# A change to a kernel

A Trainium2 kernel in raw Bass. Each change is traced through the code before it is run; then its result is given, and at the end why.

## The inputs

From the reference program:

~~~python
D_MODEL = 1024
BATCH = 1
SEQ = 256
DEPTH = 1
HEAD_DIM = 64
ROPE_DIM = HEAD_DIM // 4
ROPE_THETA = 500000.0
DIFF_HEADS = 4
DIFF_V_DIM = 2 * HEAD_DIM
NSA_HEADS = 8
NSA_KV_HEADS = 2
NSA_GROUP = NSA_HEADS // NSA_KV_HEADS
N_BRANCH = 3
CMP_BLOCK = 32
CMP_STRIDE = 16
CMP_HIDDEN = 4 * HEAD_DIM
SEL_BLOCK = 64
SEL_TOP_N = 16
WINDOW = 512
D_FF = 2816
Q_BLOCK = 128
SEL_Q_CHUNK = 64
MIX_WIDTH = DIFF_HEADS * DIFF_V_DIM + NSA_HEADS * HEAD_DIM
IN_SIZES = (DIFF_HEADS * 2 * HEAD_DIM, DIFF_HEADS * 2 * HEAD_DIM, DIFF_HEADS * DIFF_V_DIM,
            NSA_HEADS * HEAD_DIM) + (NSA_KV_HEADS * HEAD_DIM,) * 6 + (NSA_HEADS * N_BRANCH,)
IN_WIDTH = sum(IN_SIZES)
EPS = 1e-6
NEG_INF = -1e30
FORCE_SCORE = 1e9
DEPTH_2 = 2
ATTN_HEADS = 16
ATTN_KV_HEADS = 4
ATTN_GROUP = ATTN_HEADS // ATTN_KV_HEADS
ATTN_HEAD_DIM = 64
ATTN_Q_DIM = ATTN_HEADS * ATTN_HEAD_DIM
ATTN_KV_DIM = ATTN_KV_HEADS * ATTN_HEAD_DIM
ATTN_IN_DIM = ATTN_Q_DIM + 2 * ATTN_KV_DIM
WINDOW_2 = 128
def setup_inputs(seed=0):
    out = dict(first_inputs(seed))
    for name, value in second_inputs(seed + 1).items():
        if name != "x":
            out[name + "_2"] = value
    return out
def setup_inputs(seed=0):
    import zlib
    import numpy as np
    out = dict(_drawn_inputs(seed))
    spreads = {}
    factors = {'lambda_k1': 8.0,
     'lambda_q2': 8.0,
     'cmp_pe_k': 8.0,
     'attn_q_gain_2': 7.648,
     'attn_k_gain_2': 8.0,
     'gdn_norm_2': 3.486,
     'ffn_conv_b_2': 5.572,
     'attn_sinks_2': 8.0}
    for name, (base, spread) in spreads.items():
        noise = np.random.default_rng([zlib.crc32(name.encode()), seed]).standard_normal(out[name].shape)
        drawn = base * np.exp(spread * noise) if base else spread * noise
        out[name] = jnp.asarray(drawn.astype(out[name].dtype))
    for name, factor in factors.items():
        out[name] = (out[name] * factor).astype(out[name].dtype)
    return out
~~~

## The kernel

This version passes the check below. Parts that the changes do not touch are left out, as marked.

~~~python
from contextlib import ExitStack
import numpy as _np
import concourse.bass as bass
from concourse import mybir
SEQ, D = 256, 1024
ITEM = 2048
EPS = 1e-6
# ... lines 8 to 13 stand in the diff
          "small": 448}
CONSTS = {"ident": 128, "causal": 128, "before": 128, "upto": 128, "tril": 128, "levels": 128 * len(LEVELS),
          "cmp_valid": 32, "own_head": 8, "spread": 128, "rope": 32, "inv_freq": 8, "ones": 128}
COUNTS = [("ff1", 33), ("mix_in", 15), ("mix_out", 4), ("ff2", 33), ("att_in", 6), ("att_out", 4),
          ("glu1", 36), ("gdn_qkv", 16), ("gdn_z", 8), ("gdn_out", 8), ("glu2", 36)]
FIRST, N_ITEMS = {}, 0
for _name, _n in COUNTS:
    FIRST[_name] = N_ITEMS
    N_ITEMS += _n
FFNS = {"ff1": (22, False, 0), "ff2": (22, False, 22), "glu1": (24, True, 44), "glu2": (24, True, 68)}
TURNS = ["ff1", "mix_in", "mix_out", "ff2", "att_in", "att_out", "glu1", "gdn_qkv", "gdn_out0", "gdn_out1", "glu2"]
NORMS = ["ff1", "mix_in", "ff2", "att_in", "glu1", "gdn_qkv", "glu2"]
RESULTS = ["ff1", "mix_out", "ff2", "att_out", "glu1", "gdn_out", "glu2"]
MIX_ORDER = [9, 0, 1, 2, 3, 11, 12, 13, 14, 4, 5, 6, 7, 8, 10]
TURN_AT = [3, 4, 5, 6, 10, 11, 12]
def two_blocks(nc, ins, out):
# ... lines 30 to 32 left out
    with ctx:
        def sb(name, shape, dt=f32):
            return ctx.enter_context(nc.sbuf_tensor(name, shape, dt))
        def sem(name):
            return ctx.enter_context(nc.semaphore(name))
# ... lines 38 to 42 left out
        with nc.sbuf_tensor("z_silu", [128, 8, 512], f32) as z_silu:
# ... lines 44 to 47 left out
        xn = sb("xn", [128, 2, D])
# ... lines 49 to 62 left out
        def P(name):
            return columns(par, PARAMS, name)
        def C(name):
            return columns(con, CONSTS, name)
        def spread(ap, n, axis=2):
            ap = ap.unsqueeze(axis)
            shape = list(ap.shape)
            shape[axis] = n
            return ap.broadcast_to(tuple(shape))
        ident = C("ident")
        gains = P("gains").rearrange("p (n k) -> p n k", k=8)
        levels = C("levels").rearrange("p (l c) -> p l c", c=128)
        bank = [ctx.enter_context(nc.psum_tensor(f"bank{i}", [128, 512], f32)) for i in range(8)]
# ... lines 76 to 94 left out
        proj = room(2, 2816)
        heads = room(14, SEQ)
        expo = room(2, 512)
        expoT = room(2, 512)
# ... lines 99 to 102 left out
        window_part = rot.rearrange("p a b -> p (a b)")[:, 0:512]
        kc_diag = room(2, 16)
        v_cmp = room(128)
        v_diag = room(8, 64)
        cmp_s = room(2, 8, 16)
        mixed = room(1024)
        c_expT = room(2, 128)
# ... lines 110 to 112 left out
        qkv = room(2, 4096)
# ... lines 114 to 116 left out
        low_T = [xn[:, t, 0:512] for t in range(2)]
        qk_T = [xn[:, t, 512:1024] for t in range(2)]
        level = [[qkv[:, t, 0:512], qkv[:, t, 512:1024]] for t in range(2)]
# ... lines 120 to 122 left out
        k_decayed = post_gain[:, 512:1024]
# ... lines 124 to 133 left out
        half = small(16)
# ... lines 135 to 138 left out
        neg_max = small(2, 32)
        total = small(2, 32)
        coef = small(2, 32)
        r16 = small(2, 20)
# ... lines 143 to 146 left out
        one_s = small(1)
# ... lines 148 to 152 left out
        qk_rstd = head_rstd[:, 0:32]
# ... lines 154 to 156 left out
        decay_rest = small(16)
# ... lines 158 to 168 left out
        x_ready = sem("x_ready")
        squares_ready, variance_ready, rstd_ready = sem("squares_ready"), sem("variance_ready"), sem("rstd_ready")
        rows_ready, turned, turned_hi, turned_lo = sem("rows_ready"), sem("turned"), sem("turned_hi"), sem("turned_lo")
# ... lines 172 to 179 left out
        small_product, small_copied = sem("small_product"), sem("small_copied")
# ... lines 181 to 186 stand in the diff
        c_turned, c_copied, c_blocks = sem("c_turned"), sem("c_copied"), sem("c_blocks")
# ... lines 188 to 190 left out
        c_probs_turned, c_probsT, c_out, c_out_read = sem("c_probs_turned"), sem("c_probsT"), sem("c_out"), sem("c_out_read")
# ... lines 192 to 194 left out
        g_sums, g_sums_read, g_exps = sem("g_sums"), sem("g_sums_read"), sem("g_exps")
        g_variance = sem("g_variance")
        g_squares, g_normed, g_qk_turned, g_qk_copied = sem("g_squares"), sem("g_normed"), sem("g_qk_turned"), sem("g_qk_copied")
        d_rows, d_diff, d_exp, d_masked = sem("d_rows"), sem("d_diff"), sem("d_exp"), sem("d_masked")
        d_mats, d_mats_turned, d_mats_T = sem("d_mats"), sem("d_mats_turned"), sem("d_mats_T")
        d_level, d_first, d_first_turned, d_first_T = sem("d_level"), sem("d_first"), sem("d_first_turned"), sem("d_first_T")
        d_prod, d_prod_copied, d_step, d_applied = sem("d_prod"), sem("d_prod_copied"), sem("d_step"), sem("d_applied")
        d_inv_step, d_inv = sem("d_inv_step"), sem("d_inv")
        r_inputs, r_keys, r_new, r_new_copied = sem("r_inputs"), sem("r_keys"), sem("r_new"), sem("r_new_copied")
        r_state, r_state_copied, r_read, r_rhs = sem("r_state"), sem("r_state_copied"), sem("r_read"), sem("r_rhs")
        r_out, r_out_read = sem("r_out"), sem("r_out_read")
        z_tanh, z_used = sem("z_tanh"), sem("z_used")
        o_squares, o_variance, o_rstd, o_normed = sem("o_squares"), sem("o_variance"), sem("o_rstd"), sem("o_normed")
        lam_args, lam_expo, trig_args, trig_done = sem("lam_args"), sem("lam_expo"), sem("trig_args"), sem("trig_done")
        HEADS = {"mix_in": [], "att_in": []}
        for n in range(8):
            HEADS["mix_in"].append((n % 4, 4 + n % 4, n // 4, 1792 + 128 * (n % 4), 128, n // 4, 128 * (n % 4)))
        for branch in range(2):
# ... lines 213 to 221 stand in the diff
        GROUPS_BEFORE = {"mix_in": 0, "att_in": len(GROUPS["mix_in"])}
# ... lines 223 to 230 left out
        def nsa_scale(k):
# ... lines 232 to 237 stand in the diff
            return 4 * TURNS.index(name)
# ... lines 239 to 289 left out
        def _(pe):
# ... lines 291 to 299 left out
            def left(k, a=0, b=SEQ):
                if k >= 8:
                    return hT_hi[:, k - 8, a:b], hT_lo[:, k - 8, a:b]
# ... lines 303 to 318 stand in the diff
                n_tiles, conv, f0 = FFNS[name]
                turn_rows(name, xn)
                def tile(f, i, q):
# ... lines 322 to 324 left out
                    to = bank[4 + f % 4]
                    for part in range(2):
                        for k in range(8):
                            at = 1024 * part + 128 * k
                            if f == 0 and part == 0 and k % 2 == 0:
                                pe.wait_ge(turned_lo, turn(name) + k // 2 + 1)
# ... lines 331 to 397 left out
            def attention(layer):
                groups, base = GROUPS[layer], GROUPS_BEFORE[layer]
                def scores(n):
# ... lines 401 to 403 left out
                    if n >= 2:
                        pe.wait_ge(expo_ready, base + n - 1)
                    mask = 0 if t == 0 else (2 if layer == "att_in" else 1)
                    nc.tensor.matmul(to[:, :], ident_b[:, :], masks[:, mask, :], start=True, stop=False)
                    for c in range(count):
                        q, k, half_of, _, _, _, _ = HEADS[layer][h0 + c]
                        rows = slice(64 * half_of, 64 * half_of + 64)
                        last = nc.tensor.matmul(to[:, width * c:width * c + width],
                                                heads[rows, q, 128 * t:128 * t + 128], heads[rows, k, 0:width],
# ... lines 413 to 419 stand in the diff
                        last = nc.tensor.transpose(bank[6 + n % 2][:, 128 * b:128 * b + 128],
                                                   expo[:, n % 2, 128 * b:128 * b + 128], ident)
                    last.then_inc(expo_turned, 1)
                def values(n):
                    t, h0, count = groups[n]
# ... lines 425 to 432 stand in the diff
                            s = 128 * ((t + 1) * c + kt)
                            last = nc.tensor.matmul(bank[b][:, at:at + width], expoT[:, n % 2, s:s + 128],
                                                    proj[:, kt, v:v + width], start=kt == 0, stop=kt == t)
                    last.then_inc(pv_done, 1)
# ... lines 437 to 445 left out
            def mixer_projection():
                for p, b in enumerate(MIX_ORDER):
# ... lines 448 to 489 left out
                        nc.tensor.matmul(bank[2][:, 0:128], C("spread")[0:15, :], v_cmp[0:15, :],
                                         start=True, stop=True).then_inc(c_spread, 1)
                    if p == 12:
                        pe.wait_ge(c_operands, 1)
                        pe.wait_ge(heads_copied, 6)
                        for t in range(2):
                            for j in range(4):
                                last = nc.tensor.matmul(bank[t][:, 32 * j:32 * j + 32],
# ... lines 498 to 515 stand in the diff
                pe.wait_ge(c_hidden, 1)
# ... lines 517 to 535 left out
                def rows(j):
                    pe.wait_ge(g_silu_ready, j + 1)
                    if j >= 3:
                        pe.wait_ge(g_rows_copied, j - 2)
                    for t in range(2):
                        for n in range(2):
                            last = nc.tensor.transpose(bank[j % 3][:, 256 * t + 128 * n:256 * t + 128 * n + 128],
                                                       g_conv[j % 3][:, 256 * n + 128 * t:256 * n + 128 * t + 128],
                                                       ident)
                    last.then_inc(g_rows_turned, 1)
# ... lines 546 to 705 left out
            ffn("ff2")
# ... lines 707 to 713 stand in the diff
            turn_rows("gdn_qkv", xn)
            convolved()
            for b in range(4):
                delta(b)
            turn_rows("gdn_out0", qkv[:, :, 2048:3072])
            pe.wait_ge(turned_lo, turn("gdn_out0") + 4)
            turn_rows("gdn_out1", qkv[:, :, 3072:4096])
            aT_ready("gdn_out1")
            project_out("gdn_out", 2)
            ffn("glu2")
        @block.scalar
        def _(act):
            done = [0]
            def link(instruction):
                done[0] += 1
                instruction.then_inc(act_step, 1)
                act.wait_ge(act_step, done[0])
            def split(i, r=0):
                if i >= N_ITEMS:
                    return
                act.wait_ge(slot_loaded[i % 3], 16 * (i // 3 + 1) + 16 * r)
                if i >= 3:
                    act.wait_ge(item_done, i - 2 + 3 * r)
                nc.scalar.activation(w_hi[:, i % 3, :], raw[:, i % 3, :], ACT.Copy).then_inc(w_hi_done, 1)
            def turn_out(name, scale):
# ... lines 739 to 747 stand in the diff
                n = NORMS.index(name)
                for t in range(2):
                    if n == 0:
                        act.wait_ge(x_loaded[t], 16)
                    else:
                        act.wait_ge(x_ready, 2 * n + t - 1)
                    nc.scalar.activation(xn[:, t, :], x[:, t, :], ACT.Square, accum_out=sumsq[:, t:t + 1])\
                        .then_inc(squares_ready, 1)
            def pre_norm(name):
                norm_squares(name)
                n = NORMS.index(name)
                if n == 0:
                    split(0)
                turn_out(name, lambda k: gains[:, n, k:k + 1])
                if n == 0:
                    split(1)
                split(FIRST[name] + 2)
                if n == 0:
                    set_up()
# ... lines 767 to 856 left out
            def splits(first, n):
                for i in range(first, first + n):
                    split(i + 3)
            def mix_squared(t):
                act.wait_ge(mix_sum, t + 1)
                nc.scalar.activation(heads_squared(t), xn[:, t, 0:512], ACT.Square).then_inc(mix_squares, 1)
            def attention(layer):
                for n, (t, h0, count) in enumerate(GROUPS[layer]):
                    base, width = GROUPS_BEFORE[layer], 512 // count
                    act.wait_ge(neg_max_ready, base + n + 1)
                    if n >= 2:
                        act.wait_ge(expo_turned, base + n - 1)
                    for c in range(count):
                        cols = slice(width * c, width * c + width)
                        last = nc.scalar.activation(expo[:, n % 2, cols], bank[4 + n % 2][:, cols], ACT.Exp,
                                                    bias=neg_max[:, t, h0 + c:h0 + c + 1],
                                                    accum_out=total[:, t, h0 + c:h0 + c + 1])
# ... lines 874 to 884 stand in the diff
                    act.wait_ge(item_done, FIRST["gdn_qkv"] + k + 1)
# ... lines 886 to 940 left out
            def z_gate(i):
                act.wait_ge(item_done, FIRST["gdn_z"] + i + 1)
                nc.scalar.activation(z_silu[:, i, :], bank[3 + 4 * (i % 2)][:, :], ACT.Tanh, scale=0.5).then_inc(z_tanh, 1)
            def out_squares(b, t):
                act.wait_ge(r_out_read, 2 * b + 2)
                nc.scalar.activation(qkT[:, 8 * t + 2 * b:8 * t + 2 * b + 2, :].rearrange("p a c -> p (a c)"),
                                     qkv[:, t, 2048 + 512 * b:2560 + 512 * b], ACT.Square).then_inc(o_squares, 1)
# ... lines 948 to 1002 left out
            attention("att_in")
            turn_out("att_out", lambda k: 1.0)
            splits(FIRST["att_out"], 3)
            ffn("glu1")
            pre_norm("gdn_qkv")
            convolved()
            for b in range(4):
                delta(b)
            out_squares(3, 0)
            out_squares(3, 1)
            z_gate(7)
            split(FIRST["gdn_z"] + 10)
            turn_out("gdn_out0", lambda k: P("gdn_norm"))
            turn_out("gdn_out1", lambda k: P("gdn_norm"))
            splits(FIRST["gdn_out"], 7)
            ffn("glu2")
        @block.gpsimd
        def _(pool):
            steps = [0]
            def link(instruction):
                steps[0] += 1
                instruction.then_inc(pool_step, 1)
                pool.wait_ge(pool_step, steps[0])
# ... lines 1026 to 1029 left out
            def load_post_gain(n):
                if n:
                    pool.wait_ge(x_ready, 2 * n)
# ... lines 1033 to 1040 left out
            def pre_norm():
                for t in range(2):
                    power_of(rstd[:, t:t + 1], rstd[:, t:t + 1])
# ... lines 1044 to 1055 left out
            def root_heads(b):
                pool.wait_ge(o_variance, b + 1)
                r = r16[:, :, 4 * b:4 * b + 4]
                nc.gpsimd.tensor_tensor(r, r, half[:, 0:1].unsqueeze(2).broadcast_to(r.shape), ALU.pow)\
                    .then_inc(o_rstd, 1)
            def gate_heads(b):
                root_heads(b)
                pool.wait_ge(o_rstd, b + 1)
                v = qkv[:, :, 2048 + 512 * b:2560 + 512 * b].rearrange("p t (h d) -> p t h d", h=4)
                link(nc.gpsimd.tensor_tensor(v, v, spread(r16[:, :, 4 * b:4 * b + 4], 128, 3), ALU.mult))
                pool.wait_ge(z_used, 2 * b + 2)
                for n in range(2):
                    o = qkv[:, :, 2048 + 512 * b + 256 * n:2304 + 512 * b + 256 * n]
                    last = nc.gpsimd.tensor_tensor(o, o, z_silu[:, 2 * b + n, :].rearrange("p (t c) -> p t c", t=2),
                                                   ALU.mult)
                last.then_inc(o_normed, 1)
# ... lines 1072 to 1079 left out
            pre_norm()
            post_norm()
            pre_norm()
            norm_heads()
            pre_norm()
            pre_norm()
            for j in range(8):
                pool.wait_ge(g_variance, j + 1)
                r = qk_rstd[:, 4 * j:4 * j + 4]
                link(nc.gpsimd.tensor_tensor(r, r, half[:, 0:1].broadcast_to(r.shape), ALU.pow))
                v = qkv[:, :, 256 * j:256 * j + 256].rearrange("p t (h d) -> p t h d", h=2)
                nc.gpsimd.tensor_tensor(v, v, spread(r.rearrange("p (t h) -> p t h", t=2), 128, 3), ALU.mult)        .then_inc(g_normed, 1)
            for b in range(4):
                for t in range(2):
                    pool.wait_ge(d_exp, 2 * b + t + 1)
                    four = level[t][0].rearrange("p (h d) -> p h d", h=4)
                    nc.gpsimd.tensor_tensor(four, four, spread(C("tril"), 4, 1), ALU.mult).then_inc(d_masked, 1)
                for n in range(len(LEVELS)):
                    for t in range(2):
                        if n == 0:
                            pool.wait_ge(d_mats_T, 2 * b + t + 1)
                        if n == 2:
                            pool.wait_ge(d_first, 2 * b + t + 1)
                        if n > 2:
                            pool.wait_ge(d_prod, 12 * b + 2 * (n - 3) + t + 1)
                        nc.gpsimd.tensor_tensor(level[t][n % 2].rearrange("p (h d) -> p h d", h=4),
                                                low_T[t].rearrange("p (h d) -> p h d", h=4), spread(levels[:, n, :], 4, 1),
                                                ALU.mult).then_inc(d_level, 1)
                if b == 0:
                    pool.wait_ge(g_exps, 1)
                else:
                    pool.wait_ge(r_state, b)
                nc.gpsimd.tensor_tensor(k_decayed.rearrange("p (k m c) -> p k m c", k=2, m=2),
                                        spread(qkv[:, 0, 1024 + 256 * b:1280 + 256 * b].rearrange("p (k c) -> p k c", k=2), 2),
                                        spread(decay_rest[:, 4 * b:4 * b + 4].rearrange("p (k m) -> p k m", k=2), 128, 3),
                                        ALU.mult).then_inc(r_keys, 1)
                if b:
                    gate_heads(b - 1)
            root_heads(3)
            pre_norm()
        @block.vector
        def _(dve):
            chain = [0]
            def link(instruction):
                chain[0] += 1
                instruction.then_inc(dve_step, 1)
                dve.wait_ge(dve_step, chain[0])
            def split(i, r=0):
                if i >= N_ITEMS:
                    return
                dve.wait_ge(w_hi_done, i + 1 + 3 * r)
                nc.vector.tensor_tensor(w_lo[:, i % 3, :], raw[:, i % 3, :], w_hi[:, i % 3, :].bitcast(f32),
                                        ALU.subtract).then_inc(w_lo_done, 1)
# ... lines 1133 to 1137 left out
            def turn_out(name, scale):
# ... lines 1139 to 1148 stand in the diff
            def pre_norm(name):
                n = NORMS.index(name)
                for t in range(2):
# ... lines 1152 to 1154 left out
                    nc.vector.tensor_scalar(xn[:, t, :], x[:, t, :], rstd[:, t:t + 1], None, ALU.mult)\
                        .then_inc(rows_ready, 1)
# ... lines 1157 to 1178 left out
            def plain_sum(name):
                for t in range(2):
                    if t == 0:
                        dve.wait_ge(y_done, RESULTS.index(name) + 1)
                    else:
                        dve.wait_ge(item_done, FIRST[name] + dict(COUNTS)[name])
                    nc.vector.tensor_tensor(x[:, t, 0:512], x[:, t, 0:512], bank[2 * t][:, :], ALU.add)
                    nc.vector.tensor_tensor(x[:, t, 512:1024], x[:, t, 512:1024], bank[2 * t + 1][:, :], ALU.add)\
                        .then_inc(x_ready, 1)
# ... lines 1188 to 1230 left out
            def mixer_projection():
                table = C("rope").rearrange("p (f t c) -> p f t c", f=2, t=2)
                for p, b in enumerate(MIX_ORDER):
# ... lines 1234 to 1264 left out
                    if p == 11:
                        dve.wait_ge(c_spread, 1)
                        nc.vector.tensor_tensor(v_diag.rearrange("p (g j) d -> p g j d", g=2),
                                                spread(bank[2][:, 0:128].rearrange("p (g d) -> p g d", g=2), 4),
                                                spread(C("own_head").rearrange("p (g j) -> p g j", g=2), 64, 3),
# ... lines 1270 to 1276 stand in the diff
                    if p == 14:
                        for t in range(2):
                            dve.wait_ge(c_out, t + 1)
                            nc.vector.tensor_tensor(xn[:, t, 512:1024].rearrange("p (h d) -> p h d", h=8),
                                                    bank[(3, 0)[t]][:, :].rearrange("p (h d) -> p h d", h=8),
                                                    spread(coef[:, t, 0:8], 64), ALU.mult).then_inc(c_out_read, 1)
            def attention_projection():
                for p in range(6):
# ... lines 1285 to 1287 left out
                    if p < 5:
                        dve.wait_ge(head_squares, p + 1)
                        r = head_rstd[:, 8 * p:8 * p + 8]
                        link(nc.vector.tensor_reduce(r, squares_of(p).rearrange("p t (h d) -> p (t h) d", d=64),
# ... lines 1292 to 1298 stand in the diff
                    dve.wait_ge(scores_ready, base + n + 1)
                    to = neg_max[:, t, h0:h0 + count]
                    last = nc.vector.tensor_reduce(to, bank[4 + n % 2][:, :].rearrange("p (h c) -> p h c", h=count),
                                                   AX.X, ALU.max, negate=True)
                    if layer == "att_in":
# ... lines 1304 to 1327 stand in the diff
                link(nc.vector.reciprocal(c[:, 0:24], total[:, t, 0:24]))
# ... lines 1329 to 1332 left out
                dve.wait_ge(pv_done, groups)
                parts = [xn[:, t, 0:512], mixed[:, 0:512], mixed[:, 512:1024], window_part]
                for b, to in enumerate(parts):
                    h = 4 if b < 2 else 8
                    first = 4 * b if b < 2 else 8 * b - 8
# ... lines 1338 to 1347 stand in the diff
                dve.wait_ge(mix_squares, t + 1)
# ... lines 1349 to 1364 stand in the diff
                    dve.wait_ge(c_copied, kv + 1)
# ... lines 1366 to 1469 left out
            def z_gate(i):
                dve.wait_ge(z_tanh, i + 1)
                nc.vector.scalar_tensor_tensor(z_silu[:, i, :], z_silu[:, i, :], 1.0, bank[3 + 4 * (i % 2)][:, :],
                                               ALU.add, ALU.mult).then_inc(z_used, 1)
            def out_variances(b):
                for t in range(2):
                    dve.wait_ge(o_squares, 2 * b + t + 1)
                    last = nc.vector.tensor_reduce(
                        r16[:, t, 4 * b:4 * b + 4], qkT[:, 8 * t + 2 * b:8 * t + 2 * b + 2, :].rearrange("p a (h d) -> p (a h) d",
                                                                                              d=128), AX.X, ALU.add)
                link(last)
                nc.vector.tensor_scalar(r16[:, :, 4 * b:4 * b + 4], r16[:, :, 4 * b:4 * b + 4], 4.0 / 128, 4.0 * EPS, ALU.mult, ALU.add)\
                    .then_inc(o_variance, 1)
# ... lines 1483 to 1556 left out
                        nc.vector.tensor_copy(rows[:, :, 0, :], spread(C("before"), 2, 1))
# ... lines 1558 to 1584 left out
                link(nc.vector.tensor_scalar(neg_sinks, P("sinks"), -1.0, None, ALU.mult))
            dve.wait_ge(con_loaded, 16)
            dve.wait_ge(par_loaded, 32)
            ffn("ff1")
# ... lines 1589 to 1595 stand in the diff
            post_norm("mix_out", 1, 1.0)
            ffn("ff2")
# ... lines 1598 to 1604 stand in the diff
            plain_sum("att_out")
            ffn("glu1")
            plain_sum("glu1")
            pre_norm("gdn_qkv")
            convolved()
            for b in range(4):
                delta(b)
            z_gate(7)
            out_variances(3)
            dve.wait_ge(o_normed, 2)
            nc.vector.memset(one_s, 1.0).then_inc(rows_ready, 2)
            split(FIRST["gdn_z"] + 10)
            dve.wait_ge(o_rstd, 4)
            v = qkv[:, :, 3584:4096].rearrange("p t (h d) -> p t h d", h=4)
            link(nc.vector.tensor_tensor(v, v, spread(r16[:, :, 12:16], 128, 3), ALU.mult))
            for half_of in range(2):
                o = qkv[:, :, 3584 + 256 * half_of:3840 + 256 * half_of]
                last = nc.vector.tensor_tensor(o, o, z_silu[:, 6 + half_of, :].rearrange("p (t c) -> p t c", t=2), ALU.mult)
            link(last)
            dve.wait_ge(o_normed, 3)
            nc.vector.memset(one_s, 1.0).then_inc(rows_ready, 2)
            turn_out("gdn_out0", lambda k: P("gdn_norm"))
            turn_out("gdn_out1", lambda k: P("gdn_norm"))
            for i in range(FIRST["gdn_out"], FIRST["gdn_out"] + 7):
                split(i + 3)
            plain_sum("gdn_out")
            ffn("glu2")
            plain_sum("glu2")
def _pack_columns(w, blocks):
    k = w.shape[0] // 128
    return w.reshape(k, 128, w.shape[1] // blocks, blocks).transpose(2, 1, 0, 3)
def _ffn_items(w_gate, w_up, w_down):
# ... lines 1637 to 1675 left out
def _parameters(a, small):
    def rows(v):
        return _np.broadcast_to(v.reshape(1, -1), (128, v.size))
# ... lines 1679 to 1685 left out
    p = {
# ... lines 1687 to 1693 left out
        "w2k": _np.broadcast_to(w2k, (128, 2, 2, 64)).reshape(128, 256),
# ... lines 1695 to 1701 stand in the diff
# ... lines 1702 to 1750 left out
~~~

## The check

Each version is built for the chip and then run in the instruction-level simulator with its race detector on. The run must end, and the outputs must be finite and agree with the reference within bounds. A version can fail by a data race, a semaphore race, a deadlock, NaN or inf, wrong values, a read of memory that it has not written, or a refusal by the build. The simulator fills memory that was never written with NaN and refuses most reads of bytes that still belong to an earlier tile.

## Change 1, to the kernel above

~~~diff
--- before.py
+++ after.py
@@ -8,6 +8,7 @@
 NEG = -1e30
 MIX_Q_ORDER = [0, 4, 1, 5, 2, 6, 3, 7]
 ATT_Q_ORDER = [8 * p + 4 * a + j for p in range(2) for j in range(4) for a in range(2)]
+ATT_HEADS = [4 * g + h for g in range(4) for h in (0, 2, 1, 3)]
 LEVELS = [1, 2, 4, 8, 16, 32, 64]
 PARAMS = {"gains": 56, "subln": 1, "gdn_norm": 1, "gdn_conv": 128, "ffn_conv": 144, "ffn_bias": 48, "pe": 32,
           "w2k": 256, "w2v": 128, "lambdas": 256, "qk_gain": 128, "sinks": 16, "a_log": 16, "dt_bias": 16,
@@ -181,6 +182,7 @@
         gates_ready, gates_tanh = sem("gates_ready"), sem("gates_tanh")
         scores_ready, neg_max_ready, expo_ready = sem("scores_ready"), sem("neg_max_ready"), sem("expo_ready")
         expo_turned, expoT_ready, pv_done = sem("expo_turned"), sem("expoT_ready"), sem("pv_done")
+        expo_normed = sem("expo_normed")
         out_read, sink_args, sink_expo = sem("out_read"), sem("sink_args"), sem("sink_expo")
         mix_sum, mix_squares = sem("mix_sum"), sem("mix_squares")
         c_twice, c_rows, c_rows_turned = sem("c_twice"), sem("c_rows"), sem("c_rows_turned")
@@ -213,9 +215,9 @@
             for n in range(8):
                 g = n // 4
                 HEADS["mix_in"].append((8 + n % 4, 12 + branch, g, 2560 + 128 * branch + 64 * g, 64, 2 + branch, 64 * n))
-        for n in range(16):
-            HEADS["att_in"].append((4 * (n // 8) + n % 4, 8 + n // 8, n // 4 % 2, 1280 + 64 * (n // 4), 64, n // 8,
-                                    64 * (n % 8)))
+        for n in ATT_HEADS:
+            HEADS["att_in"].append((4 * (n // 8) + n % 4, 8 + n // 8, n // 4 % 2, 1280 + 64 * (n // 4), 64, n // 4,
+                                    n % 4))
         HEAD_BANKS = {"mix_in": ([0.125, 0.125, 1.0, 1.0, 0.125, 0.125, 1.0], 0), "att_in": ([0.125] * 4 + [1.0], 7)}
         GROUPS = {n: [(0, 4 * g, 4) for g in range(len(h) // 4)] + [(1, 2 * g, 2) for g in range(len(h) // 2)]
                   for n, h in HEADS.items()}
@@ -232,6 +234,7 @@
             return P("subln") if k < 4 else C("ones")[:, 0:1]
         def squares_of(p):
             return mixed[:, 512 * (p % 2):512 * (p % 2) + 512].rearrange("p (t c) -> p t c", t=2)
+        turns_before = {name: n for n, name in enumerate(t for t in TURNS if t != "att_out")}
         def heads_squared(t):
             return proj[:, t, 0:512]
         def turn(name):
@@ -303,16 +306,12 @@
                 return aT_hi[:, k, a:b], aT_lo[:, k, a:b]
             def turn_rows(name, source, ready=None):
                 for t in range(2):
-                    if name == "att_out":
-                        pe.wait_ge(out_read, 2 + t + 1)
-                    else:
-                        pe.wait_ge(rows_ready, 2 * rows_before[name] + t + 1)
+                    pe.wait_ge(rows_ready, 2 * turns_before[name] + t + 1)
                     for k in range(8):
                         to = bank[4 + k // 2][:, 256 * (k % 2) + 128 * t:256 * (k % 2) + 128 * t + 128]
                         last = nc.tensor.transpose(to, source[:, t, 128 * k:128 * k + 128], ident)
                         if t == 1 and k % 2:
                             last.then_inc(turned, 1)
-            rows_before = {name: n for n, name in enumerate(t for t in TURNS if t != "att_out")}
             def aT_ready(name):
                 pe.wait_ge(turned_lo, turn(name) + 4)
             def ffn(name):
@@ -413,7 +412,10 @@
                                                 start=False, stop=c == count - 1)
                     last.then_inc(scores_ready, 1)
                 def turn_expo(n):
-                    pe.wait_ge(expo_ready, base + n + 1)
+                    if layer == "att_in":
+                        pe.wait_ge(expo_normed, n + 1)
+                    else:
+                        pe.wait_ge(expo_ready, base + n + 1)
                     if n >= 2:
                         pe.wait_ge(expoT_ready, base + n - 1)
                     for b in range(4):
@@ -425,8 +427,20 @@
                     pe.wait_ge(expoT_ready, base + n + 1)
                     if n == 0 and layer == "mix_in":
                         pe.wait_ge(c_out_read, 2)
-                    if t == 1 and h0 == 0:
+                    if t == 1 and h0 == 0 and layer == "mix_in":
                         pe.wait_ge(out_read, TILES_BEFORE[layer] + 1)
+                    if layer == "att_in":
+                        for c in range(0, count, 2):
+                            _, _, _, v, width, b, head = HEADS[layer][h0 + c]
+                            rows = slice(64 * (head % 2), 64 * (head % 2) + 64)
+                            to = bank[b][rows, :].rearrange("p (k c) -> p k c", k=2)[:, :, 128 * t:128 * t + 128]
+                            both = expoT[:, n % 2, 512 // count * c:512 // count * (c + 2)]
+                            both = both.rearrange("p (k a c) -> p k a c", k=2, c=128)
+                            for kt in range(t + 1):
+                                last = nc.tensor.matmul(to, proj[:, kt, v:v + width], both[:, :, kt, :],
+                                                        start=kt == 0, stop=kt == t)
+                        last.then_inc(pv_done, 1)
+                        return
                     for c in range(count):
                         _, _, _, v, width, b, at = HEADS[layer][h0 + c]
                         for kt in range(t + 1):
@@ -498,18 +512,16 @@
                                                         heads[:, 8 + j, 128 * t:128 * t + 128],
                                                         kc_diag.rearrange("p g c -> p (g c)"), start=True, stop=True)
                             last.then_inc(c_scores, 1)
-                    if p == 13:
+                    if p == 14:
                         for t in range(2):
                             pe.wait_ge(c_probs, t + 1)
                             last = nc.tensor.transpose(bank[2][:, 128 * t:128 * t + 128],
                                                        cmp_s[:, t].rearrange("p h c -> p (h c)"), ident)
                         last.then_inc(c_probs_turned, 1)
-                    if p == 14:
-                        pe.wait_ge(c_probsT, 1)
-                        for t in range(2):
-                            nc.tensor.matmul(bank[(3, 0)[t]][:, :], c_expT[:, t, :],
-                                             v_diag.rearrange("p h c -> p (h c)"), start=True, stop=True)\
-                                .then_inc(c_out, 1)
+                pe.wait_ge(c_probsT, 1)
+                for t in range(2):
+                    nc.tensor.matmul(bank[(3, 0)[t]][:, :], c_expT[:, t, :], v_diag.rearrange("p h c -> p (h c)"),
+                                     start=True, stop=True).then_inc(c_out, 1)
                 pe.wait_ge(heads_copied, 7)
                 pe.wait_ge(copied, 11)
             def compressed_products():
@@ -707,7 +719,6 @@
             turn_rows("att_in", xn)
             attention_projection()
             attention("att_in")
-            turn_rows("att_out", xn)
             aT_ready("att_out")
             project_out("att_out")
             ffn("glu1")
@@ -739,9 +750,14 @@
                 n = TURNS.index(name)
                 hi = hT_hi if name == "gdn_out1" else aT_hi
                 for j in range(4):
-                    act.wait_ge(turned, 4 * n + j + 1)
+                    source = bank[4 + j]
+                    if name == "att_out":
+                        source = bank[j]
+                        act.wait_ge(pv_done, GROUPS_BEFORE["att_in"] + 4 + 2 * (j + 1))
+                    else:
+                        act.wait_ge(turned, 4 * turns_before[name] + j + 1)
                     for k in range(2):
-                        last = nc.scalar.activation(hi[:, 2 * j + k, :], bank[4 + j][:, 256 * k:256 * k + 256],
+                        last = nc.scalar.activation(hi[:, 2 * j + k, :], source[:, 256 * k:256 * k + 256],
                                                     ACT.Copy, scale=scale(2 * j + k))
                     last.then_inc(turned_hi, 1)
             def norm_squares(name):
@@ -874,11 +890,10 @@
                     last.then_inc(expo_ready, 1)
                     if layer == "mix_in" and n == len(GROUPS[layer]) - 5:
                         mix_squared(0)
-                    if layer == "att_in" and n in (len(GROUPS[layer]) // 3 - 1, len(GROUPS[layer]) - 1):
-                        tile = int(n > len(GROUPS[layer]) // 3)
-                        act.wait_ge(sink_args, tile + 1)
-                        nc.scalar.activation(coef[:, tile, 16:32], coef[:, tile, 16:32], ACT.Exp)\
-                            .then_inc(sink_expo, 1)
+                    if layer == "att_in":
+                        act.wait_ge(sink_args, n + 1)
+                        sinks = coef[:, t, 16 + h0:16 + h0 + count]
+                        nc.scalar.activation(sinks, sinks, ACT.Exp).then_inc(sink_expo, 1)
             def convolved():
                 taps = P("gdn_conv").rearrange("p (f t) -> p f t", t=4)
                 for k in range(16):
@@ -1139,10 +1154,11 @@
                 n = TURNS.index(name)
                 hi, lo = (hT_hi, hT_lo) if name == "gdn_out1" else (aT_hi, aT_lo)
                 for j in range(4):
+                    source = bank[j if name == "att_out" else 4 + j]
                     dve.wait_ge(turned_hi, 4 * n + j + 1)
                     for k in range(2):
                         kk = 2 * j + k
-                        last = nc.vector.scalar_tensor_tensor(lo[:, kk, :], bank[4 + j][:, 256 * k:256 * k + 256],
+                        last = nc.vector.scalar_tensor_tensor(lo[:, kk, :], source[:, 256 * k:256 * k + 256],
                                                               scale(2 * j + k), hi[:, kk, :].bitcast(f32),
                                                               ALU.mult, ALU.subtract)
                     last.then_inc(turned_lo, 1)
@@ -1270,7 +1286,7 @@
                                                 ALU.mult).then_inc(c_operands, 1)
                     if p == 12:
                         compressed_softmax()
-                    if p == 13:
+                    if p == 14:
                         dve.wait_ge(c_probs_turned, 1)
                         nc.vector.tensor_copy(c_expT, bank[2][:, 0:256].rearrange("p (t c) -> p t c", t=2))\
                             .then_inc(c_probsT, 1)
@@ -1292,7 +1308,7 @@
                                                      AX.X, ALU.add))
                         nc.vector.tensor_scalar(r, r, 1.0 / 64, EPS, ALU.mult, ALU.add).then_inc(head_sums, 1)
                     split(FIRST["att_in"] + p + 3)
-            def attention(layer, finish):
+            def attention(layer):
                 groups, base = GROUPS[layer], GROUPS_BEFORE[layer]
                 def maximum(n):
                     t, h0, count = groups[n]
@@ -1304,24 +1320,38 @@
                         link(last)
                         last = nc.vector.tensor_tensor(to, to, neg_sinks[:, h0:h0 + count], ALU.min)
                     last.then_inc(neg_max_ready, 1)
-                    if layer == "att_in" and n in (len(groups) // 3 - 1, len(groups) - 1):
+                    if layer == "att_in":
                         dve.wait_ge(neg_max_ready, base + n + 1)
-                        nc.vector.tensor_tensor(coef[:, t, 16:32], P("sinks"), neg_max[:, t, 0:16], ALU.add)\
-                            .then_inc(sink_args, 1)
+                        nc.vector.tensor_tensor(coef[:, t, 16 + h0:16 + h0 + count], P("sinks")[:, h0:h0 + count],
+                                                to, ALU.add).then_inc(sink_args, 1)
+                def normalise(n):
+                    t, h0, count = groups[n]
+                    dve.wait_ge(sink_expo, n + 1)
+                    r = coef[:, t, h0:h0 + count]
+                    link(nc.vector.tensor_tensor(r, total[:, t, h0:h0 + count], coef[:, t, 16 + h0:16 + h0 + count],
+                                                 ALU.add))
+                    link(nc.vector.reciprocal(r, r))
+                    e = expo[:, n % 2, :].rearrange("p (h c) -> p h c", h=count)
+                    nc.vector.tensor_tensor(e, e, spread(r, 512 // count), ALU.mult).then_inc(expo_normed, 1)
                 maximum(0)
+                maximum(1)
+                if layer == "att_in":
+                    normalise(0)
                 for n, (t, h0, count) in enumerate(groups):
-                    if n + 1 < len(groups):
-                        maximum(n + 1)
                     dve.wait_ge(expo_turned, base + n + 1)
                     if n >= 2:
                         dve.wait_ge(pv_done, base + n - 1)
                     nc.vector.tensor_copy(expoT[:, n % 2, :], bank[6 + n % 2][:, :]).then_inc(expoT_ready, 1)
-                    if n == len(groups) // 3:
-                        finish(0, base + len(groups) // 3)
+                    if layer == "att_in" and n + 1 < len(groups):
+                        normalise(n + 1)
+                    if n + 2 < len(groups):
+                        maximum(n + 2)
+                    if layer == "mix_in" and n == len(groups) // 3:
+                        mix_finish(0, base + len(groups) // 3)
                     if layer == "mix_in" and n == len(groups) - 3:
                         mix_norm(0)
-                finish(1, base + len(groups))
                 if layer == "mix_in":
+                    mix_finish(1, base + len(groups))
                     mix_norm(1)
             def mix_finish(t, groups):
                 c = coef[:, t, :]
@@ -1338,10 +1368,14 @@
                     last = nc.vector.tensor_tensor(to.rearrange("p (h d) -> p h d", h=h),
                                                    bank[b][:, :].rearrange("p (h d) -> p h d", h=h),
                                                    spread(c[:, first:first + h], 512 // h), ALU.mult)
+                    if b == 1:
+                        link(last)
+                        nc.vector.tensor_tensor(xn[:, t, 0:512], xn[:, t, 0:512], mixed[:, 0:512], ALU.add)\
+                            .then_inc(mix_sum, 1)
                 last.then_inc(out_read, 1)
                 dve.wait_ge(out_read, t + 1)
-                link(nc.vector.tensor_tensor(xn[:, t, :], xn[:, t, :], mixed, ALU.add))
-                nc.vector.tensor_tensor(xn[:, t, 512:1024], xn[:, t, 512:1024], window_part, ALU.add).then_inc(mix_sum, 1)
+                for part in (mixed[:, 512:1024], window_part):
+                    link(nc.vector.tensor_tensor(xn[:, t, 512:1024], xn[:, t, 512:1024], part, ALU.add))
             def mix_norm(t):
                 o = xn[:, t, 0:512].rearrange("p (h d) -> p h d", h=4)
                 r = r16[:, t, 0:4]
@@ -1349,16 +1383,6 @@
                 link(nc.vector.tensor_reduce(r, heads_squared(t).rearrange("p (h d) -> p h d", h=4), AX.X, ALU.add))
                 power_of(nc.vector.tensor_scalar(r, r, 1.0 / 128 / 0.64, EPS / 0.64, ALU.mult, ALU.add))
                 nc.vector.tensor_tensor(o, o, spread(r, 128), ALU.mult).then_inc(rows_ready, 1)
-            def att_finish(t, groups):
-                dve.wait_ge(sink_expo, t + 1)
-                link(nc.vector.tensor_tensor(coef[:, t, 0:16], total[:, t, 0:16], coef[:, t, 16:32], ALU.add))
-                link(nc.vector.reciprocal(coef[:, t, 0:16], coef[:, t, 0:16]))
-                dve.wait_ge(pv_done, groups)
-                for b in range(2):
-                    last = nc.vector.tensor_tensor(xn[:, t, 512 * b:512 * b + 512].rearrange("p (h d) -> p h d", h=8),
-                                                   bank[b][:, :].rearrange("p (h d) -> p h d", h=8),
-                                                   spread(coef[:, t, 8 * b:8 * b + 8], 64), ALU.mult)
-                last.then_inc(out_read, 1)
             def compressed_blocks():
                 pe_terms = P("pe").rearrange("p (v l) -> p v l", v=2)
                 for kv in range(2):
@@ -1589,7 +1613,7 @@
             post_norm("ff1", 0, 0.5)
             pre_norm("mix_in")
             mixer_projection()
-            attention("mix_in", mix_finish)
+            attention("mix_in")
             turn_out("mix_out", nsa_scale)
             for i in range(FIRST["mix_out"], FIRST["mix_out"] + 3):
                 split(i + 3)
@@ -1598,7 +1622,7 @@
             post_norm("ff2", 2, 0.5)
             pre_norm("att_in")
             attention_projection()
-            attention("att_in", att_finish)
+            attention("att_in")
             turn_out("att_out", lambda k: 1.0)
             for i in range(FIRST["att_out"], FIRST["att_out"] + 3):
                 split(i + 3)
@@ -1695,7 +1719,7 @@
         "w2v": a["cmp_v_w2"][0].reshape(2, 128, 64).transpose(1, 0, 2).reshape(128, 128),
         "lambdas": rows(_np.concatenate([a["lambda_q1"], a["lambda_k1"], a["lambda_q2"], a["lambda_k2"]], 1)),
         "qk_gain": rows(_np.concatenate([a["attn_q_gain_2"], a["attn_k_gain_2"]], 1)),
-        "sinks": rows(a["attn_sinks_2"]),
+        "sinks": rows(a["attn_sinks_2"][0, ATT_HEADS]),
         "a_log": rows(a["gdn_a_log_2"]),
         "dt_bias": rows(a["gdn_dt_bias_2"]),
         "small": small,
~~~

### Trace

1. Diff, in order.
- `ATT_HEADS` is new: 0,2,1,3 within each group of four. `expo_normed` is a new semaphore.
- `HEADS["att_in"]` is reordered. Output bank becomes `n // 4` (banks 0-3) and the last field `n % 4`.
- `turns_before` moves to the shared scope. PE `turn_rows` loses its `att_out` case.
- PE `turn_expo` waits `expo_normed` for att_in. `values` gets a transposed product and waits `out_read` only for mix_in.
- PE compressed-probability transposes (bank 2) move from p 13 to p 14; the products into banks 3 and 0 follow the loop.
- `turn_rows("att_out")` is removed. ACT and DVE `turn_out` read banks 0-3 for it.
- Sink exponentials go per group. DVE gains `normalise`, `maximum` runs two ahead, and `att_finish` goes.
- `mix_finish` gives `mix_sum` earlier. The sinks are permuted on the host.

2. Groups. mix_in has 24 heads: 6 groups at t=0 and 12 at t=1, 18 in all. att_in has 16 heads: 4 groups of four, 8 groups of two, 12 in all, with `base` = 18.

3. Shapes of the new product. At t=0, count 4, c=0: `both = expoT[:, slot, 0:256]`, k=2, a=1, c=128. c=2 takes 256:512. At t=1, count 2: 0:512, k=2, a=2. `both[:, :, kt, :]` is [128,2,128]. The transposes put head c, key block kt at column 128*((t+1)c+kt), which is this layout. The stationary operand `proj[:, kt, v:v+64]` gives M=64, N=256, K=128. `to` is [64,2,128] inside one bank, starting at partition 0 or 64. The Trainium skill's TensorE page admits column positions 0/32/64/96 and up to 512 moving columns, so the operand is legal.

4. Does each head land where the output projection wants it? Pair (4g, 4g+2) has head%2 = 0, rows 0:64; k=0 puts head 4g at columns 0:256, k=1 puts 4g+2 at 256:512. Pair (4g+1, 4g+3) takes rows 64:128. Chunk 2j+k is read as `source[:, 256*k:256*k+256]` of bank j, holding features of heads 4j+2k and 4j+2k+1. That is the old natural order. V offset 1280+64*(n//4) is common to both heads of a pair, and q and k fields still follow the true head number.

5. Accumulation bits. t=1 starts in bank j clear the bits of t=0's columns on the same quadrants. Per the Trainium skill's PSUM page, only bits are cleared, not data. t=0 has one kt and is finished; t=1's two kt products run consecutively, with no other start between them.

6. Sinks. `neg_sinks`, `neg_max`, `total` and `coef` are all indexed h0+c in HEADS order, and the host permutes with the same list. The array's declaration is left out; PARAMS gives 16 columns and the neighbouring gain arrays have a leading axis, so `[0, ATT_HEADS]` fits if the sinks have it too.

7. Normalisation ordering. ACT group n: exp, then wait `sink_args >= n+1`, then sink exp increments `sink_expo`. DVE issues `sink_args` in `maximum(n)` after waiting for its own `neg_max_ready`. `normalise(n)` waits `sink_expo >= n+1`; the ScalarE queue is strict FIFO, the exp and its accumulator preceding the sink exp. Sum and reciprocal are each linked, then the in-place multiply raises `expo_normed`, for which PE waits n+1. ACT's exp(n+2) reuses the slot only after `expo_turned >= base+n+1`, later than the multiply. Broadcast shapes are [128,count,512/count]. Closed.

8. Can the DVE order hang? New order: max 0, max 1, norm 0, then per n: copy n, norm n+1, max n+2. `maximum(1)` needs scores(1), which must not lie behind `turn_expo(0)`. Worse, in mix_in n=6: `maximum(8)` now precedes `mix_finish(0)`, which gives `out_read` 1 for PE `values(6)`. So scores(8) must be issued before values(6). The PE driver loop is left out. Its bank waits (`expo_ready >= base+n-1` for n>=2) allow scores two ahead. Under an order turn n+1, scores n+2, values n, DVE's copy n, norm n+1, max n+2 meets each wait. No printed line makes the opposite order, so this stays an unseen risk.

9. `expoT` reuse: copy n waits `pv_done >= base+n-1`, meaning values(n-2) finished. The new path still increments `pv_done` once before `return`.

10. att_out reading. ACT waits 18+4+2(j+1): for j=0, 24, meaning groups 0-5 are done, and groups 4,5 are t=1 heads of bank 0. For j=3, 30 = all twelve. DVE reads after `turned_hi` 4*5+j+1, which ACT raises. Different engines thus never share bank j at once. `project_out` overwrites banks 0-3 only after `aT_ready`: `turned_lo >= 24`, all four reads finished.

11. Count of `turned`: five calls before glu1 give 20; ACT waits 4*5+j+1 = 21 onward. glu1 rows wait 11, 12, after ten increments. `turned_hi` and `turned_lo` still advance at att_out, so `turn(name)` holds. Hidden users of `turned` or of `out_read` above 2 cannot be checked.

12. Banks 2 and 3 in att_in were not output banks before. Their earlier users include head transposes in bank 3, whose copies feed `heads`; the exact waits are left out. The mixer's own uses are many groups older.

13. Mixer tail. PE p14 ends with transposes raising `c_probs_turned`; DVE p14 copies and raises `c_probsT`; PE then issues `c_out`, and DVE takes it. PE waits for `heads_copied` only afterwards, as before. Bank 2's last printed reader is `v_diag` at p 11. `values(0)` still waits `c_out_read` 2, so banks 3 and 0 are free. A product in bank 2 at p 14 is not printed.

14. `mix_finish`. At b=1, link completes the mixed[:,0:512] product (VectorE is FIFO, so b=0 too), then the add raises `mix_sum`. ACT squares columns 0:512 only; the later writes touch `mixed[:,512:]`, `window_part` and xn 512:1024. Both final adds are linked before `mix_norm` raises `rows_ready`, so the transposes of all eight blocks see them. `mixed[:,0:512]` is rewritten at t=1 only after DVE's own `out_read` wait at t=0, whose increment is on a product issued behind the read and so covers it.

15. Weighing. No printed line gives a fault. The riskiest new access is ACT and DVE reading banks 0-3 directly, closed by `pv_done` 22+2(j+1) and `aT_ready`. The remaining doubt is the unprinted PE loop at `maximum(n + 2)` before `mix_finish`, where a hang would be the first failure. The forecast is a pass.

Verdict before the run: it passes the check (chance of passing: 80 in 100).

### Result

The version passed the check.

## Why change 1 passed

A near version deadlocked:

~~~text
DeadlockException: Deadlock detected!
simulate(): machine quiescent with 13 timeline(s) still parked — deadlock:
  The program has branches, so an instruction said to be still to come may never run.
  Core 0: PE is stuck at I-3188 (Matmult, kernel.py:441): out_read (Sem153) is 2 and must be >= 3. Everything found on this core that adds to it has run; DVE I-4793 (TensorTensor, kernel.py:1309) is the last in program order.
  Core 0: DVE is stuck at I-5205 (EventSemaphore, just before kernel.py:1285): expo_turned (Sem149) is 24 and must be >= 25. PE I-3195 (Matmult, kernel.py:423) would add 1, but comes 6 instructions after I-3188, where PE is stuck; 5 more instructions would add to it.
[cut]
~~~

From that version to this one (the hunks that bear on the fault; 5 others are left out):

~~~diff
--- before.py
+++ after.py
@@ -429,5 +428,5 @@
                     if n == 0 and layer == "mix_in":
                         pe.wait_ge(c_out_read, 2)
-                    if t == 1 and h0 == 0:
+                    if t == 1 and h0 == 0 and layer == "mix_in":
                         pe.wait_ge(out_read, TILES_BEFORE[layer] + 1)
                     if layer == "att_in":
~~~

The easiest place to hang is the start of tile 1 in `values` for `att_in`. Change 1 removes `att_finish`, whose last product raised `out_read` once per tile. After that, the printed DVE code raises `out_read` only in `mix_finish`, twice in all. This version therefore limits `pe.wait_ge(out_read, TILES_BEFORE[layer] + 1)` with `and layer == "mix_in"`.

The near version kept the old condition. Its message has PE stuck on `out_read`, at 2 and needing 3, with everything that adds to it already run. DVE waits for `expo_turned` 25, which is 18 + 6 + 1, so group 6. That transpose comes after the blocked matmul on PE. Five other hunks between the two versions are left out, but the message ties the stall to `out_read` alone, and the printed hunk removes exactly that wait for `att_in`.

Dropping the wait is safe because nothing is evacuated between tiles. Tile 0 writes `128 * t` columns 0:128 and 256:384 of a bank, and tile 1 writes 128:256 and 384:512. By the Trainium skill's PSUM page, a start clears written-bits and leaves data, and tile 0's sums are already complete. ACT reads bank j after `pv_done` reaches 24, 26, 28 or 30, and DVE follows on `turned_hi`. `aT_ready("att_out")` holds back the output projection until `turned_lo` is 24.

On a chip. No chip run of this version is shown, and a pass in the simulator leaves that open.

The trace in hindsight. The forecast was right. Steps 5 and 10 decided it: tile 1 does not destroy tile 0, and the banks are read only after `pv_done`. The trace listed the narrowed `out_read` wait in step 1 but never tied it to the removed `att_finish`, and its final weighing named the bank reads instead.

Step 8 rested on the left-out PE driver loop and a supposed order; the pass settles that it does not hang. The near message shows DVE waiting on group 6, so `maximum(7)` had been issued and scores 7 likely ran before `values(4)`, one group further ahead than supposed. The pass also settles, for the simulator, step 11's hidden counter users, step 12's unprinted waits on banks 2 and 3, and step 6's sinks shape.

To carry over. When a change removes the function that raises a semaphore, recount every remaining wait on it for each layer, then check that the ordering the dropped wait gave is either unnecessary or supplied by another counter.
